# A change to a kernel

A Trainium2 kernel in raw Bass. Each change is traced through the code before it is run; then its result is given, and at the end why.

## The inputs

From the reference program:

~~~python
D_MODEL = 2048
BATCH = 1
SEQ = 256
DEPTH = 1
CHUNK = 64
Q_BLOCK = 128
SSM_WIDTH = 1024
SSM_GROUP = 16
SSM_GROUPS = SSM_WIDTH // SSM_GROUP
SSM_STATE = 64
ATTN_WIDTH = 1024
N_HEADS = 8
HEAD_DIM = ATTN_WIDTH // N_HEADS // 2
V_DIM = 2 * HEAD_DIM
IN_WIDTH = SSM_WIDTH + 3 * ATTN_WIDTH + 2 * D_MODEL
_FF_RAW = -(-8 * D_MODEL // 3)
D_FF = -(-_FF_RAW // 256) * 256
N_BUCKETS = 32
MAX_DISTANCE = 128
RMS_EPS = 1e-6
SUBLN_EPS = 1e-5
DEPTH_2 = 2
CONV_DIM = 512
CONV_K = 3
MLA_HEADS = 8
QK_NOPE = 128
QK_ROPE = 64
QK_HEAD = QK_NOPE + QK_ROPE
V_DIM_2 = 128
MLA_DIM = MLA_HEADS * V_DIM_2
Q_LORA = 512
KV_LORA = 256
ROPE_THETA = 10000.0
RWKV_HEADS = 8
RWKV_N = 64
RWKV_DIM = RWKV_HEADS * RWKV_N
DECAY_LORA = 64
A_LORA = 64
RWKV_SHIFT_SIZES = (RWKV_DIM, DECAY_LORA, RWKV_DIM, RWKV_DIM, A_LORA)
RWKV_SHIFT_DIM = 3 * RWKV_DIM + DECAY_LORA + A_LORA
RWKV_GN_EPS = 64e-5
MIX_DIM = CONV_DIM + MLA_DIM + RWKV_DIM
IN_TOTAL = sum(IN_SIZES)
LN_EPS = 1e-5
def setup_inputs(seed=0):
    out = dict(first_inputs(seed))
    for name, value in second_inputs(seed + 1).items():
        if name != "x":
            out[name + "_2"] = value
    return out
def setup_inputs(seed=0):
    import zlib
    import numpy as np
    out = dict(_drawn_inputs(seed))
    spreads = {}
    factors = {'norm1_w': 2.839,
     'lam_re': 64.0,
     'lam_im': 33.704,
     'log_step': 23.081,
     'ssm_b_re': 45.528,
     'ssm_b_im': 45.331,
     'ssm_c_re': 47.096,
     'ssm_c_im': 47.136,
     'b_glu': 8.0,
     'q_norm_w': 5.386,
     'k_norm_w': 5.582,
     'lambda_k1': 2.677,
     'lambda_k2': 4.225,
     'subln_w': 5.797,
     'norm2_w': 3.679,
     'q_norm_g_2': 8.0,
     'kv_norm_g_2': 8.0,
     'rwkv_w0_2': 3.111,
     'rwkv_w2_2': 5.172,
     'rwkv_k_k_2': 64.0,
     'rwkv_k_a_2': 5.894,
     'rwkv_gn_g_2': 46.576,
     'rwkv_gn_b_2': 48.081}
    for name, (base, spread) in spreads.items():
        noise = np.random.default_rng([zlib.crc32(name.encode()), seed]).standard_normal(out[name].shape)
        drawn = base * np.exp(spread * noise) if base else spread * noise
        out[name] = __import__('jax').numpy.asarray(drawn.astype(out[name].dtype))
    for name, factor in factors.items():
        out[name] = (out[name] * factor).astype(out[name].dtype)
    return out
~~~

## The kernel

This version passes the check below. Parts that the changes do not touch are left out, as marked.

~~~python
from contextlib import ExitStack
import numpy as np
import concourse.bass as bass
from concourse import mybir
F32 = mybir.dt.float32
F32R = mybir.dt.float32r
I32 = mybir.dt.int32
ALU = mybir.AluOpType
ACT = mybir.ActivationFunctionType
AXX = mybir.AxisListType.X
MUL, ADD, SUB, MAX = ALU.mult, ALU.add, ALU.subtract, ALU.max
T = 256
NEG = -1.0e30
MAGIC = 12582912.0
INV2PI = 0.15915494309189535
TWOPI = 6.283185
C1, C2, C3 = 6.28125, 0.0019350051879882812, 3.0199159819567e-07
DECAY = -0.6065306597126334
ARENA = 52900
BUCKETS = [(0, 165, 15), (165, 192, 14), (192, 210, 13), (210, 224, 12), (224, 233, 11), (233, 240, 10),
           (240, 244, 9), (244, 248, 8), (248, 249, 7), (249, 250, 6), (250, 251, 5), (251, 252, 4),
           (252, 253, 3), (253, 254, 2), (254, 255, 1), (255, 256, 0), (256, 257, 17), (257, 258, 18),
           (258, 259, 19), (259, 260, 20), (260, 261, 21), (261, 262, 22), (262, 263, 23), (263, 267, 24),
           (267, 271, 25), (271, 278, 26), (278, 287, 27), (287, 301, 28), (301, 319, 29), (319, 346, 30),
           (346, 383, 31)]
MATS = ["ident", "flip", "bd", "ones", "si", "eye", "lv01", "lv23", "lv45", "causal", "rot"]
COLS = ["eps6", "eps5", "epsg", "halfpi", "sgn", "nsgn", "par0", "par1", "half0", "half1", "freq"]
NFIRST = 128 * 4 + 3 * T + len(COLS)
NCONST = NFIRST + 128 * (len(MATS) - 4)
def constants():
    s, t = np.meshgrid(np.arange(128), np.arange(128), indexing="ij")
    row, low = s % 64, t % 64
    m = {
        "ident": s == t, "flip": s + t == 127, "bd": s // 64 == t // 64, "ones": s >= 0,
        "si": np.where(t < 64, row < low, row <= low), "eye": row == low,
        "causal": np.where(t <= s, 0.0, NEG),
        "rot": np.where((s == t + 32) & (t % 64 < 32), -1.0, 0.0) + np.where((s == t - 32) & (t % 64 >= 32), 1.0, 0.0),
    }
    for n in (0, 2, 4):
        b = np.where(t < 64, 1 << n, 2 << n)
        m[f"lv{n}{n + 1}"] = (row // (2 * b) == low // (2 * b)) & (row % (2 * b) < b) & (low % (2 * b) >= b)
    p = np.arange(128)
    top = p < 64
    c = {
        "eps6": 1e-6 + 0.0 * p, "eps5": 1e-5 + 0.0 * p, "epsg": 64e-5 + 0.0 * p, "halfpi": np.pi / 2 + 0.0 * p,
        "sgn": np.where(top, -1.0, 1.0), "nsgn": np.where(top, 1.0, -1.0),
        "par0": (p // 16) % 2 == 0, "par1": (p // 16) % 2 == 1, "half0": top, "half1": ~top,
        "freq": 10000.0 ** (-2.0 * (p % 32) / 64.0),
    }
    rows = [np.broadcast_to(np.arange(T), (128, T)), np.broadcast_to(np.arange(2 * T) % 64 != 0, (128, 2 * T))]
    parts = [m[k] for k in MATS[:4]] + rows + [c[k][:, None] for k in COLS] + [m[k] for k in MATS[4:]]
    return np.ascontiguousarray(np.concatenate([np.asarray(x, np.float32) for x in parts], axis=1))
class Marks:
    def __init__(self, sem, *names):
        self.sem, self.per, self.made_so_far = sem, len(names), 0
        self.at = {n: i + 1 for i, n in enumerate(names)}
    def __call__(self, name, turn=0):
        return self.sem, self.per * turn + self.at[name]
    def made(self, name, turn=0):
        self.made_so_far += 1
        assert self.made_so_far == self.per * turn + self.at[name], (name, turn)
        return self.sem
class Job:
    def __init__(self, name, W, pieces, KT, home, tokens=False, first=0):
        self.name, self.W, self.pieces, self.KT = name, W, pieces, KT
        self.home, self.tokens, self.first = home, tokens, first
class Pace:
    def __init__(self, ends):
        self.ends, self.t, self.due, self.cap = ends, 0, 0.0, 0
    def go(self, n):
        a, self.t = self.t, max(self.t, min(self.t + n, self.cap))
        return range(a, self.t)
    def share(self, w):
        self.due += w
        n = int(self.due + 1e-6)
        self.due -= n
        return self.go(n)
    def until(self, name):
        return self.go(max(self.ends[name] - self.t, 0))
    def limit(self, name):
        self.cap, self.due = self.ends[name], 0.0
HEADS = ((0, 1, 4, 5), (2, 3, 6, 7))
DIFF_TURNS = (("S", 0), ("T", 0), ("OS", 0), ("T", 1), ("O", 1), ("N", 0),
              ("S", 2), ("T", 2), ("OS", 2), ("T", 3), ("O", 3), ("N", 1))
MLA_TURNS = tuple((x, u) for u in range(4) for x in "STO")
RWKV_SHARES = [2, 2, 5, 1, 1.5, 1, 1.5, 1.5, 0.75] + [0.75, 1.25] * 5 + [1, 1.5, 0.75, 0.75, 0.75, 1, 1.5, 1, 3]
def rwkv_turns():
    for i in range(len(RWKV_SHARES) + 1):
        for c in range(2):
            if 0 <= i - c < len(RWKV_SHARES):
                yield c, i - c, RWKV_SHARES[i - c]
def v3(a, n):
    return a.rearrange("p (a b) -> p a b", a=n)
def flat(a):
    return a.rearrange("p a b -> p (a b)")
def pair(x, i):
    return flat(x[:, 2 * i:2 * i + 2, :])
def build(nc, A, out):
    with ExitStack() as ctx:
        program(nc, A, out, ctx)
def program(nc, A, out, ctx):
    def sem(name):
        return ctx.enter_context(nc.semaphore(name))
    def marks(name, *names):
        return Marks(sem(name), *names)
    arena = ctx.enter_context(nc.sbuf_tensor("arena", [128, ARENA], F32))
    base = nc.lookup_mloc(arena).addr
    posi = ctx.enter_context(nc.sbuf_tensor("posi", [128, T], I32))
    bank_ = [ctx.enter_context(nc.psum_tensor(f"bank{i}", [128, 512], F32)) for i in range(8)]
    B = [b[:, :] for b in bank_]
    toep = nc.dram_tensor("toep", (8, 512), F32, kind="Internal").ap()
    kept = nc.dram_tensor("kept", (2, 2, 128, 2048), F32, kind="Internal").ap()
    at = [0]
    def place(name, n, kind=F32):
        o = at[0]
        at[0] += -(-n // 8) * 8
        assert at[0] <= ARENA, (name, at[0])
        return nc.alloc_sbuf_tensor_at(name, [128, n], kind, offset=base + 4 * o)
    def alloc(name, n):
        return place(name, n)[:, :]
    class Pair:
        def __init__(self, name, n):
            self.h, self.l = place(name + "_hi", n, F32R), place(name + "_lo", n, F32R)
        def hi(self, a, b):
            return self.h[:, a:b]
        def lo(self, a, b):
            return self.l[:, a:b]
        def hi_f(self, a, b):
            return self.h[:, a:b].bitcast(F32)
        def lo_f(self, a, b):
            return self.l[:, a:b].bitcast(F32)
        def tile(self, k):
            return self.hi(256 * k, 256 * k + 256), self.lo(256 * k, 256 * k + 256)
    cst = alloc("cst", NCONST)
    M = {k: cst[:, 128 * i:128 * i + 128] for i, k in enumerate(MATS[:4])}
    M.update({k: cst[:, NFIRST + 128 * i:NFIRST + 128 * i + 128] for i, k in enumerate(MATS[4:])})
    iota, reset = cst[:, 512:512 + T], cst[:, 512 + T:512 + 3 * T]
    K = {k: cst[:, 512 + 3 * T + i:512 + 3 * T + i + 1] for i, k in enumerate(COLS)}
    ident, eye, halves = M["ident"], M["eye"][:, 0:64], cst[:, 512 + 3 * T + COLS.index("half0"):512 + 3 * T + COLS.index("half0") + 2]
    LV = [M[f"lv{n // 2 * 2}{n // 2 * 2 + 1}"][:, 64 * (n % 2):64 * (n % 2) + 64] for n in range(6)]
    pcol = alloc("pcol", 256)
    omu = alloc("omu", 32)
    xt = v3(alloc("xt", 4096), 2)
    XX = Pair("XX", 4096)
    RAW, PARTS = 4, 3
    raw = [alloc(f"raw{i}", 1024) for i in range(RAW)]
    wp = [Pair(f"wp{i}", 1024) for i in range(PARTS)]
    sqr = [alloc(f"sqr{i}", 512) for i in range(2)]
    rsd = alloc("rsd", 256)
    lamc = alloc("lamc", 8)
    dg, ss, bns, mv, rs = rsd, alloc("ss", 8), alloc("bns", 48), alloc("mv", 8), alloc("rs", 8)
    PHASE = at[0]
    at[0] = (ARENA - 384) // 8 * 8
    prow = [alloc("prow0", 128), alloc("prow1", 128)]
    first_row = alloc("first_row", 128)
    PC, rows_, nrow = {"norm1": 0}, [], 16
    def param(key, pieces):
        nonlocal nrow
        n = pieces[0][0]
        if nrow // 128 != (nrow + n - 1) // 128:
            nrow = 128
        for m, c, vec in pieces:
            rows_.append((prow[nrow // 128][nrow % 128:nrow % 128 + m, c:c + vec.shape[0] // m],
                          vec.rearrange("(a b) -> a b", a=m)))
        PC[key] = nrow
        nrow += n
    def col(key, i=0):
        return pcol[:, PC[key] + i:PC[key] + i + 1]
    param("norm2", [(16, 0, A["norm2_w"][0])])
    param("bglu", [(8, 0, A["b_glu"][0])])
    param("ssmd", [(8, 0, A["ssm_d"][0])])
    param("qw", [(1, 0, A["q_norm_w"][0]), (1, 64, A["q_norm_w"][0])])
    param("kw", [(1, 0, A["k_norm_w"][0]), (1, 64, A["k_norm_w"][0])])
    param("subln", [(1, 0, A["subln_w"][0])])
    for l in range(2):
        mu = A["rwkv_mu_2"][l]
        param(f"mu{l}", [(4, 0, mu[0:512])])
        param(f"muk{l}", [(4, 0, mu[576:1088])])
        param(f"muv{l}", [(4, 0, mu[1088:1600])])
        param(f"muw{l}", [(1, 0, mu[512:576]), (1, 64, mu[1600:1664])])
        assert PC[f"muw{l}"] == PC[f"mu{l}"] + 12
    for k, n, vec in (("w0", 4, A["rwkv_w0_2"]), ("a0", 4, A["rwkv_a0_2"]), ("kk", 4, A["rwkv_k_k_2"]),
                      ("ka", 4, A["rwkv_k_a_2"]), ("gng", 4, A["rwkv_gn_g_2"]), ("gnb", 4, A["rwkv_gn_b_2"]),
                      ("rk", 4, A["rwkv_r_k_2"].rearrange("l a b -> l (a b)")),
                      ("conv", 12, A["conv_w_2"].rearrange("l a b -> l (a b)")), ("qg", 4, A["q_norm_g_2"]),
                      ("kvg", 2, A["kv_norm_g_2"]), ("lng", 16, A["ln_g_2"]), ("lnb", 16, A["ln_b_2"])):
        param(f"{k}0", [(2 * n, 0, vec.rearrange("l a -> (l a)"))])
        PC[f"{k}1"] = PC[f"{k}0"] + n
    assert nrow <= 256
    at[0] = PHASE
    sgsA, vM, uT = v3(alloc("sgsA", 2048), 8), v3(alloc("vM", 2048), 2), v3(alloc("uT", 2048), 8)
    QK = at[0]
    qT, kT = alloc("qT", 2048), alloc("kT", 2048)
    halves_heads = lambda a: a.rearrange("p (t h s) -> p t h s", t=2, h=8)
    qh, kh = halves_heads(qT), halves_heads(kT)
    yT = uT
    SCR = at[0]
    cf = [alloc(f"cf{i}", 32) for i in range(19)]
    (LR, LI, dt, th, mag, n_, f, tmp, sn, cs, abr, abi, den, nr, fr, fi, t1_, t2_, fa) = cf
    lam, step = [alloc("lam0", 128), alloc("lam1", 128)], alloc("step", 64)
    X1, X2 = v3(alloc("X1", 1024), 8), v3(alloc("X2", 1024), 8)
    BP = [alloc("BP0", 1024), alloc("BP1", 1024)]
    BT = [alloc(f"BT{i}", 256) for i in range(2)]
    CT = [v3(alloc(f"CT{i}", 384), 3) for i in range(2)]
    qkn = alloc("qkn", 64)
    UNITS = at[0]
    br, bi, m1, m2, m3, m4 = [alloc(f"sb{i}", 512) for i in range(6)]
    tb, tbl, lamv, lt = alloc("tb", 32), alloc("tbl", 384), v3(alloc("lamv", 256), 4), alloc("lt", 128)
    at[0] = UNITS
    sets = [{k: alloc(f"u_{k}{i}", n) for k, n in (("fr", 512), ("co", 512), ("si", 512), ("zi", 1024), ("z", 1024), ("p", 1024))}
            for i in range(2)]
    at[0] = SCR
    sga, sgsB = v3(alloc("sga", 4096), 16), v3(alloc("sgsB", 2048), 8)
    AFTER = at[0]
    aT = v3(alloc("aT", 2048), 8)
    Hb = v3(alloc("Hb", 2048), 8)
    nrm = [(alloc(f"nsq{i}", 512), alloc(f"nsd{i}", 512)) for i in range(2)]
    DE = [(alloc(f"dE0{i}", 384), alloc(f"dE1{i}", 384), alloc(f"dpT{i}", 384), alloc(f"dst{i}", 16)) for i in range(2)]
    at[0] = QK
    YP = Pair("YP", 2048)
    at[0] = AFTER
    MM = Pair("MM", 4096)
    sig = [alloc(f"sig{i}", 512) for i in range(2)]
    def sgs(c):
        return (sgsA, sgsB)[c // 2][:, 4 * (c % 2):4 * (c % 2) + 4, :]
    at[0] = PHASE
    FF = Pair("FF", 44 * T)
    gt = [alloc(f"gt{i}", 512) for i in range(4)]
    at[0] = (ARENA - 1024) // 8 * 8
    ang, nn, cosT, sinT = alloc("ang", T), alloc("nn", T), alloc("cosT", T), alloc("sinT", T)
    at[0] = (ARENA - 1024) // 8 * 8
    csq = alloc("csq", 2 * T)
    at[0] = PHASE
    mixT = v3(flat(xt), 16)
    kpe = alloc("kpe", T)
    LAYER = at[0]
    w2a2 = alloc("w2a2", 512)
    rx, kx, vx = v3(alloc("rx", 1024), 4), v3(alloc("kx", 1024), 4), v3(alloc("vx", 1024), 4)
    rg, wa = v3(alloc("rg", 1024), 4), alloc("wa", T)
    ckv, cq = v3(alloc("ckv", 512), 2), v3(alloc("cq", 1024), 4)
    mg, cu = v3(alloc("mg", 2048), 8), v3(alloc("cu", 1024), 4)
    cy = mixT[:, 0:4, :]
    LOCAL = at[0]
    RB, wide = [], []
    for c in range(2):
        wide.append(alloc(f"r_AQ{c}", 1024))
        b = {k: alloc(f"r_{k}{c}", 512) for k in ("sg", "a", "t0", "kk", "kp", "kb", "y", "bon")}
        b["cum"], b["t1"] = wide[c][:, 0:512], wide[c][:, 512:1024]
        b["AR"], b["PB"], b["PK"] = alloc(f"r_AR{c}", 1024), alloc(f"r_PB{c}", 1536), flat(mixT[:, 4 + 4 * c:8 + 4 * c, :])
        b["wc"], b["rn"], b["rv"] = alloc(f"r_wc{c}", 8), alloc(f"r_rn{c}", 8), alloc(f"r_rv{c}", 8)
        b["AQ"] = wide[c]
        b["bti"], b["kti"], b["bh"], b["kh"], b["Vt"], b["KH"] = b["a"], b["sg"], b["kb"], b["kk"], b["y"], b["kp"]
        b["LA"], b["LB"], b["X"], b["XT"], b["P"] = b["t0"], b["kk"], b["a"], b["sg"], b["kb"]
        b["AU"] = [pair(rx, c), pair(kx, c)]
        b["FT"], b["ST"], b["yo"], b["v"] = b["t0"], b["kk"], b["kb"], b["a"]
        RB.append(b)
    at[0] = LAYER
    MXr, MXc = Pair("MXr", 1024), Pair("MXc", 1024)
    at[0] = LOCAL
    qn, kn = v3(alloc("qn", 2048), 8), v3(alloc("kn", 2048), 8)
    vM2 = v3(alloc("vM2", 2048), 2)
    qp = v3(alloc("qp", 1024), 4)
    rtmp, kp2 = alloc("rtmp", 512), alloc("kp2", T)
    ME = [(alloc(f"mP{i}", 384), alloc(f"mpT{i}", 384), alloc(f"mst{i}", 8)) for i in range(2)]
    OWN = at[0]
    CQ, CK = Pair("CQ", 1024), Pair("CK", 512)
    at[0] = OWN
    MXa = Pair("MXa", 2048)
    at[0] = LOCAL
    xr, lng, lnb = v3(alloc("xr", 4096), 2), alloc("lng", 2048), alloc("lnb", 2048)
    jobs = []
    def add(name, W, pieces, KT, home, **kw):
        jobs.append(Job(name, W, pieces, KT, home, **kw))
    def cols(name, n, W, c0, KT, home, **kw):
        for c in range(n):
            add(f"{name}{c}", W, [(c0 + 512 * c, 512)], KT, home, **kw)
    w1 = A["w_in"][0]
    cols("u", 2, w1, 0, 16, "AV")
    cols("q", 2, w1, 1024, 16, "AA", tokens=True)
    cols("k", 2, w1, 2048, 16, "AA", tokens=True)
    cols("v", 2, w1, 3072, 16, "AV", tokens=True)
    cols("gs", 4, w1, 4096, 16, "AA")
    cols("ga", 4, w1, 6144, 16, "AA")
    cols("glu", 2, A["w_glu"][0], 0, 8, "AA")
    cols("pa", 4, A["w_proj_attn"][0], 0, 8, "VV")
    cols("ps", 4, A["w_proj_ssm"][0], 0, 8, "VV")
    cols("wo", 4, A["w_out"][0], 0, 16, "VV", tokens=True)
    for c in range(11):
        add(f"fg{c}", A["w_ffn_gate"][0], [(512 * c, 512)], 16, "AA")
        add(f"fu{c}", A["w_ffn_up"][0], [(512 * c, 512)], 16, "VV")
    cols("fd", 4, A["w_ffn_down"][0], 0, 44, "VV", tokens=True)
    for l in range(2):
        W, Wq, Wk = A["w_in_2"][l], A["w_uq_2"][l], A["w_ukv_2"][l]
        add(f"misc{l}", W, [(4416, 64), (5504, 64), (2816, 64), (2816, 64), (2560, 256)], 16, "VA")
        for name, c, home in (("rk", 4480, "VV"), ("rv", 4992, "VV"), ("rr", 3904, "VV"), ("cq", 2048, "AV"),
                              ("rg", 5568, "AA"), ("cc", 512, "AV"), ("ch", 1024, "VV"), ("cg", 1536, "AA"),
                              ("mg0", 2880, "AA")):
            add(f"{name}{l}", W, [(c, 512)], 16, home)
        add(f"pq{l}", Wq, [(192 * i + 128, 64) for i in range(8)], 4, "AV")
        for c in range(2):
            add(f"nq{c}{l}", Wq, [(192 * (4 * c + i), 128) for i in range(4)], 4, "AV")
        for c in range(2):
            add(f"kn{c}{l}", Wk, [(256 * (4 * c + i), 128) for i in range(4)], 2, "AV")
        for c in range(2):
            add(f"vn{c}{l}", Wk, [(256 * (4 * c + i) + 128, 128) for i in range(4)], 2, "AV", tokens=True)
        for name, c, home in (("mg1", 3392, "AA"), ("cb", 0, "VV")):
            add(f"{name}{l}", W, [(c, 512)], 16, home)
        for c in range(4):
            add(f"xo{c}{l}", A["w_out_2"][l], [(512 * c, 512)], 16, "VV", first=12, tokens=True)
    STEP, PIECE, ENDS, OF, NA, NV, na, nv, filled = [], [], {}, {}, {}, {}, 0, 0, [0] * RAW
    for i, j in enumerate(jobs):
        j.banks = (0, 1) if i % 2 == 0 else (2, 3)
        for m in range(0, j.KT, 2):
            k, p = (j.first + m) % j.KT, len(PIECE)
            filled[p % RAW] += 16 * len(j.pieces)
            PIECE.append((j, k, filled[p % RAW], m + 2 == j.KT))
            STEP += [(j, k, p, 0, m == 0), (j, k + 1, p, 1, False)]
        OF[j.name], ENDS[j.name], j.over = j, len(STEP), len(PIECE)
        j.freed = []
        for h in j.home:
            na, nv = na + (h == "A"), nv + (h == "V")
            j.freed.append((h, na if h == "A" else nv))
        NA[j.name], NV[j.name] = na, nv
    NP = len(PIECE)
    s_raw = [sem(f"s_raw{i}") for i in range(RAW)]
    s_ones, s_cst, s_pos, s_n1, s_par = sem("s_ones"), sem("s_cst"), sem("s_pos"), sem("s_n1"), sem("s_par")
    s_x = [sem("s_x0"), sem("s_x1")]
    s_s5, s_at, s_tp, s_hb, s_lora, s_out = (sem("s_s5"), sem("s_at"), sem("s_tp"), sem("s_hb"), sem("s_lora"),
                                             sem("s_out"))
    s_c5 = sem("s_c5")
    s_kept, s_gb, s_xr = sem("s_kept"), sem("s_gb"), [sem(f"s_xr{c}") for c in range(4)]
    s_hi, s_lo, s_mm = sem("s_hi"), sem("s_lo"), sem("s_mm")
    s_evA, s_evV, s_fence = sem("s_evA"), sem("s_evV"), sem("s_fence")
    EV = {"A": s_evA, "V": s_evV}
    def freed(j, i):
        h, n = OF[j].freed[i]
        return EV[h], n
    def emptied(e, name):
        e.wait_ge(s_evA, NA[name])
        e.wait_ge(s_evV, NV[name])
    def over(name):
        return s_mm, OF[name].over
    XQ, XS, XA, XD = marks("x_sq", "q"), marks("x_sum", "s"), marks("x_root", "s"), marks("x_diag", "r", "d")
    XTR, NH, NL, LY = marks("x_turn", "t"), marks("x_hi", "h"), marks("x_lo", "l"), marks("ln_y", "y")
    LNS, LNR, LX, YT = marks("ln_stat", "b"), marks("ln_mv", "m", "r"), marks("ln_x", "x"), marks("y_tok", "m", "b")
    LNA, OA, OUT = marks("ln_root", "s"), marks("out_a", "a"), marks("out_v", "o")
    RSA, RSV = marks("rstd_a", "s"), marks("rstd_v", "r")
    NST, NHI, NLV = marks("n_st", "s"), marks("n_hi", "h"), marks("n_lo", "l")
    PCP, PCV, ZERO = marks("pc_t", "c1", "c2"), marks("pc_v", "c1", "c2", "fix"), marks("zero", "z")
    SSP, SLT, SA = marks("ssm_p", "x"), marks("ssm_t", "lam"), marks("ssm_a", "dt", "mag", "fa", "cs")
    SV = marks("ssm_v", "li", "th", "tmp", "n1", "n2", "f1", "f2", "f3", "f4", "f5", "t2", "den", "rd", "nr", "u2",
               "fr0", "v2", "fi0", "fi", "re2", "re", "im2", "im", "bp")
    BPJ, CPJ, WTR = marks("bproj", "b"), marks("cproj", "c"), marks("wtr", "t")
    TA, WT, GEL = marks("turn_a", "p", "w", "co"), marks("wt", "w"), marks("gelu", "g")
    TU, ROT, YV = marks("turn_v", "fr", "st"), marks("rot", "z", "zi"), marks("ssm_y", "y")
    SCN = marks("scan", "s", "si", "co")
    DP, DA, DB, DN = marks("tbl", "t"), marks("dn_sq", "q"), marks("dn_t", "t"), marks("dn_v", "n")
    DQ, DR, DC = marks("dn_root", "s"), marks("dn_rec", "r"), marks("dn_c", "c")
    def qk_block(m):
        x = qT if m < 4 else kT
        return x[:, 512 * (m % 4):512 * (m % 4) + 512]
    DL, DLA = marks("lam_v", "l1", "l2", "l3", "lam", "hb"), marks("lam_a", "e")
    SC, EXP, TR, PT, OVP = marks("sc", "m0", "m1"), marks("exp", "e0", "e1"), marks("ptr", "t"), marks("pT", "p"), marks("pv", "o")
    DS = marks("soft", "mx0", "mx1", "rc0", "rc1", "lm", "e1", "p")
    OE, OSD, OQ, ONP, ONV = marks("o_a", "o"), marks("o_sd", "s"), marks("o_sq", "q"), marks("o_t", "n"), marks("o_v", "r", "o")
    YSA, YSV, ASA, ASV = marks("y_hi", "h"), marks("y_lo", "l"), marks("a_hi", "h"), marks("a_lo", "l")
    GV, GA, YSL = marks("glu_v", "g"), marks("glu_hi", "h"), marks("glu_lo", "l")
    GSP, MSA, MSV = marks("m_p", "a"), marks("m_hi", "h"), marks("m_lo", "l")
    FSA, FSV = marks("f_hi", "h"), marks("f_lo", "l")
    ROV, ROA = marks("ang_v", "c", "f", "n1", "n2", "c1", "c2", "c3", "s", "m"), marks("ang_a", "sin", "abs", "cos")
    MV, MA = marks("misc_v", "w1", "w2"), marks("misc_a", "t")
    SH, CH, CG = marks("shift", "a", "b", "c", "d"), marks("conv", "a", "b", "c"), marks("cgate", "g")
    BXA, BXV, RXA, RXV = marks("c_hi", "h"), marks("c_lo", "l"), marks("r_hi", "h"), marks("r_lo", "l")
    CQA, CQP = marks("c_sq", "q0", "q1", "k0"), marks("c_sum", "q", "k")
    RPE, RV_, RPO = marks("rope_t", "r"), marks("rope_v", "a", "d"), marks("rope_p", "c")
    MSC, MEX, MTR, MPT, MOV = marks("msc", "s"), marks("mexp", "e"), marks("mtr", "t"), marks("mpT", "p"), marks("mpv", "o")
    MS = marks("msoft", "mx", "ms", "rc", "p")
    MOE, MXA, MXV = marks("mo_v", "o"), marks("mo_hi", "h"), marks("mo_lo", "l")
    RT = [marks(f"rw_t{c}", "l1", "l2", "kk", "kr", "rk", "vt", "pb0", "pb1", "ta", "tb", "pk0", "pk1", "tk", "L0", "q",
                "p1", "xx1", "xt1", "p2", "xx2", "xt2", "p3", "xx3", "xt3", "p4", "xx4", "xt4", "p5", "xt5",
                "au0", "au1", "rf0", "rf1", "s0", "s1", "s2", "y0", "y1", "mean", "var", "vr") for c in range(2)]
    RV = [marks(f"rw_v{c}", "cum", "sg", "t1", "mx", "rt", "kp0", "kp", "kk", "kb", "rr", "bti", "bh", "rk", "bon",
                "pb0", "pb1", "la", "pk0", "pk1", "x0", "q", "xx1", "xt1", "xx2", "xt2", "xx3", "xt3", "xx4", "xt4", "xt5",
                "au1", "rp0", "ft0", "rp1", "ft1", "s0", "s1", "s2", "yc", "rv", "g1", "g2", "out") for c in range(2)]
    RA = [marks(f"rw_a{c}", "sg", "a", "n", "em", "ec", "ew", "ei", "vt", "ta", "tb", "tk", "p1", "p2", "p3", "p4", "p5",
                "au0", "y0", "y1", "sd") for c in range(2)]
    RG = [marks(f"rw_p{c}", "kk0", "t0", "at", "kti", "kh", "xt0", "m1", "m2", "m3", "m4", "m5", "ft", "v") for c in range(2)]
    NORM = {"cq0": (0, 2, 0), "ck0": (2, 1, 1), "cq1": (3, 2, 2), "ck1": (5, 1, 3)}
    def normed(key, m):
        return NLV("l", NORM[key][0] + m)
    def slot_of(p):
        return p % RAW, p % PARTS
    wide3 = lambda a, n, m: a.unsqueeze(1).broadcast_to([128, n, m])
    c4 = lambda a: a.rearrange("p (c t) -> p c t", c=4)
    v2 = lambda a: a.rearrange("p (c t) -> p c t", c=2)
    n4 = lambda a: a.rearrange("p (n s) -> p n s", n=4)
    n8 = lambda a: a.rearrange("p (n s) -> p n s", n=8)
    q4 = lambda a: a.rearrange("p (q n s) -> p q n s", q=2, n=4)
    by_chunk = lambda a: a.rearrange("p (n h s) -> p n h s", n=4, h=2)
    blk = ctx.enter_context(nc.Block())
    @blk.sync
    def _(e):
        e.dma_start(cst[:, 0:NFIRST], A["consts"][:, 0:NFIRST]).then_inc(s_ones, 16)
        for h in range(2):
            for t in range(2):
                c = slice(1024 * h, 1024 * h + 1024)
                e.dma_start(xt[:, t, c], A["x"][0, 128 * t:128 * t + 128, c]).then_inc(s_x[h], 16)
        def weights(p):
            j, k, _, _ = PIECE[p]
            r = p % RAW
            if p >= RAW:
                e.wait_ge(s_lo, p - RAW + 1)
            dst, o = raw[r].rearrange("p (t c) -> p t c", t=2), 0
            for c, w in j.pieces:
                src = j.W[128 * k:128 * k + 256, c:c + w].rearrange("(t p) c -> p t c", p=128)
                e.dma_start(dst[:, :, o:o + w], src).then_inc(s_raw[r], 16)
                o += w
        for p in range(4):
            weights(p)
        for i, name in enumerate(("lam_re", "lam_im")):
            e.dma_start(lam[i][0:32, :], A[name][0].rearrange("(n q) p -> n (q p)", q=2)).then_inc(s_s5, 16)
        e.dma_start(step, A["log_step"][0].partition_broadcast(128)).then_inc(s_s5, 16)
        for d, name in ((br, "ssm_b_re"), (bi, "ssm_b_im")):
            src = A[name][0].rearrange("(n q) p c -> q p n c", q=2)
            for q in range(2):
                e.dma_start(d[64 * q:64 * q + 64, :].rearrange("p (n c) -> p n c", n=32), src[q]).then_inc(s_s5, 16)
        cv = lambda n: A[n][0].rearrange("g c p -> (g c) p").rearrange("(i q) p -> q i p", q=128)
        for p in range(4, NP):
            if p == 6:
                for d, name in ((X1, "ssm_c_re"), (X2, "ssm_c_im")):
                    for q in range(2):
                        e.dma_start(d[:, :, 64 * q:64 * q + 64], cv(name)).then_inc(s_c5, 16)
            elif p == 8:
                e.dma_start(posi[:, :], A["positions_2"][0].partition_broadcast(128)).then_inc(s_pos, 16)
                e.dma_start(cst[:, NFIRST:NCONST], A["consts"][:, NFIRST:NCONST]).then_inc(s_cst, 16)
            for l, name in enumerate(("fd3", "xo30")):
                if p == OF[name].over + 3:
                    e.wait_ge(*over(name))
                    e.dma_start(w2a2[0:64, :], A["rwkv_w2_2"][l]).then_inc(s_lora, 16)
                    e.dma_start(w2a2[64:128, :], A["rwkv_a2_2"][l]).then_inc(s_lora, 16)
            weights(p)
        for m in range(8):
            c, t = m // 2, m % 2
            e.wait_ge(*OUT("o", m))
            e.dma_start(out[0, 128 * t:128 * t + 128, 512 * c:512 * c + 512], xr[:, t, 512 * c:512 * c + 512]).then_inc(s_out, 16)
        e.wait_ge(s_out, 16 * 8)
    @blk.tensor
    def _(e):
        at, taken = Pace(ENDS), {}
        def bank(b, s, value):
            if b in taken:
                e.wait_ge(*taken[b])
            taken[b] = (s, value)
        def mm(o, lhsT, rhs, start, stop):
            return e.matmul(o, lhsT, rhs, start=start, stop=stop, skip_group_check=True)
        def operand(j, k):
            n, l = j.name[:-1], j.name[-1]
            if j.name == "u0" and k % 2 == 0:
                e.wait_ge(*NL("l", k // 2))
            elif j.name == "fg0" and k % 2 == 0:
                e.wait_ge(*NL("l", 8 + k // 2))
            elif j.name == "glu0" and k % 2 == 0:
                e.wait_ge(*YSV("l", k // 2))
            elif j.name == "pa0" and k % 2 == 0:
                e.wait_ge(*ASV("l", k // 2))
# ... lines 466 to 484 left out
        def moving(j, k):
            n = j.name
            if n[:3] == "glu":
                return YP.tile(k)
            if n[:2] == "pa":
                return XX.tile(8 + k)
            if n[:2] == "wo":
                return MM.tile(k)
            if n[:2] == "fd":
                return FF.tile(k)
            if n[:2] in ("nq", "pq"):
                return CQ.tile(k)
            if n[:2] in ("kn", "vn"):
                return CK.tile(k)
            if n[:2] == "xo":
                return MXc.tile(k) if k < 4 else MXa.tile(k - 4) if k < 12 else MXr.tile(k - 12)
            return XX.tile(k)
# ... lines 502 to 526 left out
        def main(steps):
            for t in steps:
                step(t)
        def ones(b, x, first, last):
            mm(B[b][:, 0:256], M["ones"], x[:, 0:256], first, False)
            return mm(B[b][:, 0:256], M["ones"], x[:, 256:512], False, last)
# ... lines 533 to 549 left out
        def entered(stage):
            for g in range(10):
                if g < 8:
                    turned_x(stage, g)
                if g > 1:
                    main(at.go(2))
# ... lines 556 to 574 left out
        def s_weights(i):
            bank(7, *WT("w", i))
            e.wait_ge(*SV("bp"))
            e.wait_ge(*SSP("x"))
            e.transpose(B[7][:, 0:128], BP[0][:, 128 * i:128 * i + 128], ident)
            e.transpose(B[7][:, 128:256], BP[1][:, 128 * i:128 * i + 128], ident)
            e.transpose(B[7][:, 256:384], X1[:, i, :], ident)
            e.transpose(B[7][:, 384:512], X2[:, i, :], ident).then_inc(WTR.made("t", i), 1)
        def s_result(t):
            i, r = t // 2, 2 * (t % 2)
            if r == 0:
                bank(6, *YV("y", i))
            e.wait_ge(*SCN("co", t))
            u = sets[t % 2]
            for m, (w, x, part) in enumerate(((0, "zi", 0), (1, "zi", 1), (2, "p", 1), (1, "p", 0))):
                for k in range(2):
                    c = 32 * (r + k)
                    last = mm(B[6][c:c + 32, 0:256], CT[i % 2][:, w, c:c + 32], u[x][:, 512 * k + 256 * part:512 * k + 256 * part + 256],
                              m == 0, m == 3)
            last.then_inc(CPJ.made("c", t), 1)
# ... lines 595 to 625 left out
        def d_scores(c, u):
            h, k = HEADS[c][u], 2 * u + c
            if k == 0:
                e.wait_ge(*DC("c", 7))
                e.wait_ge(*DL("hb"))
            for m in range(2):
                b, rw = B[4 + m], slice(64 * m, 64 * m + 64)
                bank(4 + m, *EXP(f"e{m}", k))
                mm(b[:, 0:128], qh[rw, 0, h, :], kh[rw, 0, h, :], True, False)
                mm(b[:, 0:128], M["flip"], Hb[:, h, 128:256], False, False)
                mm(b[:, 128:384], qh[rw, 1, h, :], kh[rw, :, h, :], False, False)
                mm(b[:, 128:384], M["flip"], Hb[:, h, :], False, True).then_inc(SC.made(f"m{m}", k), 1)
        def turned(b, P, s, release):
            bank(b, *release)
            for i in range(3):
                tr = e.transpose(B[b][:, 128 * i:128 * i + 128], P[:, 128 * i:128 * i + 128], ident)
            tr.then_inc(s, 1)
        def attended(b, V, h, pT, o, first, s):
            mm(B[b][:, o:o + 256], V[:, 0, 128 * h:128 * h + 128], pT[:, 0:256], first, False)
            mm(B[b][:, o + 128:o + 256], V[:, 1, 128 * h:128 * h + 128], pT[:, 256:384], False, True).then_inc(s, 1)
# ... lines 646 to 680 left out
        def r_stage(l, c, i):
            X, a, b = RB[c], 4 + 2 * c, 5 + 2 * c
            P_, V_, A_, G_ = RT[c], RV[c], RA[c], RG[c]
            AR, AQ, Vt, KH = n8(X["AR"]), n8(X["AQ"]), n8(X["Vt"]), n8(X["KH"])
            PB, PK = X["PB"].rearrange("p (q n k s) -> p q n k s", q=2, n=4, k=3), q4(X["PK"])
            FT, ST, AU = n8(X["FT"]), n8(X["ST"]), [n4(x) for x in X["AU"]]
            half = (slice(0, 64), slice(64, 128))
            def blocks(z, left, right):
                for m in range(8):
                    w = slice(64 * m, 64 * m + 64)
                    for h in half:
                        r_ = right[h, w] if right is not None else ident[h, h]
                        last = mm(B[z][h, w], left[h, w], r_, m == 0, m == 7)
                return last
            def by_token(z, x):
                for n in range(4):
                    last = mm(B[z][:, 2 * n:2 * n + 2], x[:, 128 * n:128 * n + 128], halves, n == 0, n == 3)
                return last
            def by_channel(z, x):
                for n in range(4):
                    for q in range(2):
                        last = mm(B[z][half[q], 128 * n:128 * n + 128], x[:, 2 * n + q:2 * n + q + 1].broadcast_to([128, 64]),
                                  ident, n == 0, n == 3)
                return last
            def turned(z, tile):
                for n in range(4):
                    tr = e.transpose(B[z][:, 128 * n:128 * n + 128], tile(n), ident)
                return tr
            def crossed(src, k0, k1):
                bank(a, *V_(k0, l))
                bank(b, *V_(k1, l))
                for n in range(4):
                    for h in range(2):
                        for q in range(2):
                            m = 2 * n + h
                            last = mm(B[(a, b)[q]][half[h], 128 * n:128 * n + 128], src[half[q], 64 * m:64 * m + 64],
                                      AR[half[q], m, :], n == 0, n == 3)
                            if n == 3 and h == 1:
                                last.then_inc(P_.made((k0, k1)[q], l), 1)
            if i == 0:
# ... lines 721 to 725 left out
                for j in range(2):
                    for key, z, h in (("l1", a, half[0]), ("l2", b, half[1])):
                        w = 128 * (2 * c + j)
                        last = mm(B[z][:, 256 * j:256 * j + 256], w2a2[h, w:w + 128], wa[h, :], j == 0, j == 1)
                        if j:
                            last.then_inc(P_.made(key, l), 1)
# ... lines 732 to 853 left out
            elif i == 27:
                bank(a, *V_("g1", l))
                e.wait_ge(*V_("rv", l))
                by_channel(a, X["rv"]).then_inc(P_.made("vr", l), 1)
                main(at.until(f"rg{l}"))
        e.wait_ge(s_cst, 16)
        for l in range(2):
# ... lines 861 to 877 left out
            for i in range(3):
                n = 2 if i < 2 else 1
                x = pair(qp, i) if i < 2 else kpe
                bank(4 + i, *RV_("a", 3 * l + i))
                mm(B[4 + i][:, 0:256 * n], M["rot"], x, True, True).then_inc(RPE.made("r", 3 * l + i), 1)
# ... lines 883 to 918 left out
    def _(e):
        at = Pace(ENDS)
        tt, ts, stt = e.tensor_tensor, e.tensor_scalar, e.scalar_tensor_tensor
        def lo(d, src, hi):
            return tt(d, src, hi, SUB)
        def split(p):
            r, q = slot_of(p)
            e.wait_ge(s_hi, p + 1)
            lo(wp[q].lo(0, 1024), raw[r], wp[q].hi_f(0, 1024)).then_inc(s_lo, 1)
        def evac(j):
            n, l = j.name[:-1], j.name[-1]
            b = [B[x] for x in j.banks]
            if n not in ("gs", "ga", "glu", "rg", "cg", "mg0", "mg1") and n[:2] != "fg":
                e.wait_ge(*over(j.name))
            if n in HOME:
# ... lines 934 to 977 left out
            elif n == "misc":
                l = int(l)
                p = b[0][:, 0:256]
                ts(wa, p, omu[:, 16 * l + 12:16 * l + 13], None, MUL).then_inc(MV.made("w1", l), 1)
                e.wait_ge(*MV("w1", l))
                stt(out=wa[:, 1:256], in0=p[:, 0:255], scalar=col(f"muw{l}"), in1=wa[:, 1:256], op0=MUL, op1=ADD).then_inc(MV.made("w2", l), 1)
                e.tensor_copy(kpe, b[0][:, 256:512]).then_inc(s_evV, 1)
            elif n in ("rk", "rv", "rr"):
                z = ("rk", "rv", "rr").index(n)
# ... lines 987 to 1032 left out
        def main(steps):
            for t in steps:
                j, _, p, i, _ = STEP[t]
                if i:
                    if p + 3 < NP and not (t + 1 == ENDS[j.name] and j.name in ("wo3", "xo30")):
                        split(p + 3)
                    if t + 1 == ENDS[j.name]:
                        evac(j)
# ... lines 1041 to 1062 left out
        HOME = {"u": uT}
        at.limit("gs2")
        def roots(stage):
            e.wait_ge(*XQ("q", 8 * stage + 7))
            e.tensor_reduce(rs[:, 0:2], v3(ss, 2), AXX, ADD).then_inc(XS.made("s", stage), 1)
            e.wait_ge(*XA("s", stage))
            e.reciprocal(rs[:, 2:4], rs[:, 2:4]).then_inc(XD.made("r", stage), 1)
            e.wait_ge(*XD("r", stage))
            for t in range(2):
                last = ts(dg[:, 128 * t:128 * t + 128], ident, rs[:, 2 + t:3 + t], None, MUL)
            last.then_inc(XD.made("d", stage), 1)
        def rest_of_x(stage, g):
            n, b, w = 8 * stage + g, B[4 + g % 4], slice(512 * g, 512 * g + 512)
            e.wait_ge(*NH("h", n))
            if stage < 2:
                for k in range(2):
                    w = slice(512 * g + 256 * k, 512 * g + 256 * k + 256)
                    last = stt(out=XX.lo(w.start, w.stop), in0=b[:, 256 * k:256 * k + 256], scalar=col(("norm1", "norm2")[stage], 2 * g + k),
                               in1=XX.hi_f(w.start, w.stop), op0=MUL, op1=SUB)
            else:
                last = lo(XX.lo(w.start, w.stop), b if stage == 2 else sqr[g % 2], XX.hi_f(w.start, w.stop))
            last.then_inc(NL.made("l", n), 1)
# ... lines 1085 to 1117 left out
        e.wait_ge(*DL("l1"))
        e.tensor_reduce(lamc[:, 0:2], v3(lt, 2), AXX, ADD).then_inc(DL.made("l2"), 1)
        e.wait_ge(*SV("th"))
        ts(n_, th, INV2PI, MAGIC, MUL, ADD).then_inc(SV.made("n1"), 1)
# ... lines 1122 to 1184 left out
        def turn(t):
            u, F = sets[t % 2], f[:, 2 * t:2 * t + 2]
            if t > 1:
                e.wait_ge(*TA("co", t - 2))
            for k in range(2):
                last = ts(u["fr"][:, 256 * k:256 * k + 256], iota, F[:, k:k + 1], MAGIC, MUL, ADD)
            last.then_inc(TU.made("fr", t), 1)
        def rest(t):
            u = sets[t % 2]
            e.wait_ge(*TA("p", t))
            e.wait_ge(*TU("fr", t))
            stt(out=u["fr"], in0=u["fr"], scalar=MAGIC, in1=u["si"], op0=SUB, op1=SUB).then_inc(TU.made("st", t), 1)
        def s_result(t):
            if t % 2:
                i = t // 2
                e.wait_ge(*CPJ("c", t))
                stt(out=yT[:, i, :], in0=uT[:, i, :], scalar=col("ssmd", i), in1=B[6][:, 0:256], op0=MUL, op1=ADD).then_inc(YV.made("y", i), 1)
        two = lambda a: v3(a, 2)
        four = lambda a: a.rearrange("p (k r t) -> p k r t", k=2, r=2)
        e.wait_ge(s_tp, 16)
# ... lines 1205 to 1207 left out
        for t in range(16):
            u = sets[t % 2]
            frames = lambda key: v3(u[key], 2).unsqueeze(2).broadcast_to([128, 2, 2, 256])
            frame = lambda key, k: u[key][:, 256 * k:256 * k + 256].unsqueeze(1).broadcast_to([128, 2, 256])
            if t < 15:
# ... lines 1213 to 1251 left out
        for m in range(10):
            if m < 8:
                x = v3(qk_block(m), 8)
                tt(x, x, qkn[:, 8 * m:8 * m + 8].unsqueeze(2).broadcast_to([128, 8, 64]), MUL).then_inc(DN.made("n", m), 1)
            if m > 1:
# ... lines 1257 to 1342 left out
        def r_stage(l, c, i):
            X, a, b = RB[c], B[4 + 2 * c], B[5 + 2 * c]
            P_, V_, A_, G_ = RT[c], RV[c], RA[c], RG[c]
            AR, AQ, LA = n8(X["AR"]), n8(X["AQ"]), n8(X["LA"])
            PB, PK = X["PB"].rearrange("p (q n k s) -> p q n k s", q=2, n=4, k=3), q4(X["PK"])
            rc, kc, vc = pair(rx, c), pair(kx, c), pair(vx, c)
            def own(x, key, j):
                return x[:, 256 * j:256 * j + 256], col(f"{key}{l}", 2 * c + j)
# ... lines 1351 to 1412 left out
            elif i == 20:
                e.wait_ge(*G_("ft", l))
                R = X["AR"].rearrange("p (n h a s) -> p n h a s", n=4, h=2, a=2)
# ... lines 1416 to 1430 left out
            elif i == 27:
# ... lines 1432 to 1440 left out
                last.then_inc(V_.made("g2", l), 1)
                main(at.until(f"rg{l}"))
                e.wait_ge(*V_("g2", l))
                e.wait_ge(s_evA, NA[f"rg{l}"])
                tt(pair(mixT, 6 + c), X["yo"], pair(rg, c), MUL).then_inc(V_.made("out", l), 1)
        e.wait_ge(s_cst, 16)
        for l in range(2):
# ... lines 1448 to 1544 left out
    def _(e):
        at = Pace(ENDS)
        def act(o, x, func, bias=0.0, scale=1.0):
            return e.activation(o, x, func, bias=bias, scale=scale)
        def hi(d, src):
            return act(d, src, ACT.Copy)
        def split(p):
            r, q = slot_of(p)
            e.wait_ge(s_raw[r], PIECE[p][2])
            if p >= PARTS:
                e.wait_ge(s_mm, p - PARTS + 1)
            hi(wp[q].hi(0, 1024), raw[r]).then_inc(s_hi, 1)
        def squares(stage, at_, i, x):
            n = 8 * stage + i
            if n > 1:
                e.wait_ge(*XQ("q", n - 2))
            e.activation(sqr[i % 2], x, ACT.Square, bias=0.0, scale=1.0, accum_out=ss[:, at_:at_ + 1]).then_inc(XQ.made("q", n), 1)
        def roots(stage):
            e.wait_ge(*XS("s", stage))
            act(rs[:, 2:4], rs[:, 0:2], ACT.Sqrt, bias=K["eps6"], scale=1.0 / 2048).then_inc(XA.made("s", stage), 1)
# ... lines 1565 to 1583 left out
        def evac(j):
# ... lines 1585 to 1611 left out
            elif n in ("gs", "ga"):
                for i in range(2):
                    d = pair(sgs(int(l)), i) if n == "gs" else pair(sga, 2 * int(l) + i)
                    act(d, b[i], ACT.Sigmoid).then_inc(s_evA, 1)
            elif n in ("rg", "mg0", "mg1"):
                for i in range(2):
                    act(pair(rg, i) if n == "rg" else pair(mg, 2 * int(n[2]) + i), b[i], ACT.Silu).then_inc(s_evA, 1)
            elif n == "cg":
                e.wait_ge(*CH("c", 4 * int(l) + 3))
# ... lines 1621 to 1653 left out
            elif n == "misc":
                e.wait_ge(*MV("w2", int(l)))
                act(wa[0:64, :], wa[0:64, :], ACT.Tanh).then_inc(MA.made("t", int(l)), 1)
                act(flat(ckv), b[1], ACT.Copy).then_inc(s_evA, 1)
            elif n == "cb":
# ... lines 1659 to 1661 left out
        def main(steps):
            for t in steps:
                j, _, p, i, _ = STEP[t]
                if i:
                    if p + 3 < NP:
                        split(p + 3)
                    if t + 1 == ENDS[j.name]:
                        evac(j)
        def root(b, D, eps, ev):
            act(rsd[:, 0:256], B[b][:, 0:256], ACT.Sqrt, bias=eps, scale=1.0 / D).then_inc(RSA.made("s", ev), 1)
# ... lines 1672 to 1686 left out
        HOME = {"u": uT}
# ... lines 1688 to 1726 left out
        def angle(t):
            u = sets[t % 2]
            if t > 1:
                e.wait_ge(*SCN("si", t - 2))
            for k in range(2):
                last = act(u["si"][:, 256 * k:256 * k + 256], iota, ACT.Identity, scale=f[:, 2 * t + k:2 * t + k + 1])
            last.then_inc(TA.made("p", t), 1)
        def turn(t):
            u = sets[t % 2]
            e.wait_ge(*TU("st", t))
            act(u["si"], u["fr"], ACT.Sin, scale=-TWOPI)
            act(u["fr"], u["fr"], ACT.Abs).then_inc(TA.made("w", t), 1)
            e.wait_ge(*TA("w", t))
            if t > 1:
                e.wait_ge(*SCN("co", t - 2))
            act(u["co"], u["fr"], ACT.Sin, scale=-TWOPI, bias=K["halfpi"]).then_inc(TA.made("co", t), 1)
        def s_weights(i):
            ct = flat(CT[i % 2])
            e.wait_ge(*WTR("t", i))
            if i > 1:
                e.wait_ge(*CPJ("c", 2 * i - 3))
            act(BT[i % 2], B[7][:, 0:256], ACT.Copy)
            act(ct[:, 0:256], B[7][:, 256:512], ACT.Copy)
            act(ct[:, 256:384], B[7][:, 256:384], ACT.Copy, scale=-1.0).then_inc(WT.made("w", i), 1)
# ... lines 1751 to 1776 left out
        def d_scores(c, u):
            k = 2 * u + c
            st = DE[c][3]
            for m in range(2):
                mx, sm, E, b = st[:, 4 * m:4 * m + 2], st[:, 4 * m + 2:4 * m + 4], DE[c][m], B[4 + m]
                e.wait_ge(*DS(f"mx{m}", k))
                e.activation(E[:, 0:128], b[:, 0:128], ACT.Exp, bias=mx[:, 0:1], scale=1.0, accum_out=sm[:, 0:1])
                e.activation(E[:, 128:384], b[:, 128:384], ACT.Exp, bias=mx[:, 1:2], scale=1.0,
                             accum_out=sm[:, 1:2]).then_inc(EXP.made(f"e{m}", k), 1)
# ... lines 1786 to 1836 left out
        def r_stage(l, c, i):
            X, a, b = RB[c], B[4 + 2 * c], B[5 + 2 * c]
            P_, V_, A_, G_ = RT[c], RV[c], RA[c], RG[c]
# ... lines 1840 to 1861 left out
            elif i == 5:
# ... lines 1863 to 1867 left out
                PB = X["PB"].rearrange("p (q n k s) -> p n q k s", q=2, n=4, k=3)
# ... lines 1869 to 1886 left out
            elif i == 27:
                main(at.until(f"rg{l}"))
        for l in range(2):
            at.limit(f"mg0{l}")
# ... lines 1891 to 1941 left out
            e.wait_ge(*LNR("m", l))
            act(rs[:, 4:6], v3(mv[:, 0:4], 2)[:, :, 1], ACT.Sqrt, bias=K["eps5"], scale=1.0).then_inc(LNA.made("s", l), 1)
            if l == 0:
                at.limit("mg01")
# ... lines 1946 to 1951 left out
    def _(e):
        at = Pace(ENDS)
# ... lines 1954 to 2014 left out
        def r_stage(l, c, i):
            X = RB[c]
            P_, V_, A_, G_ = RT[c], RV[c], RA[c], RG[c]
            AR = n8(X["AR"])
            LT = X["PB"].rearrange("p (q n k s) -> p q n k s", q=2, n=4, k=3)[:, :, :, 0, :]
            def mask(lev):
                tt(q4(X["LB"] if lev % 2 else X["LA"]), LT, LV[lev].unsqueeze(1).unsqueeze(1).broadcast_to([128, 2, 4, 64]),
                   MUL).then_inc(G_.made(f"m{lev}", l), 1)
# ... lines 2023 to 2055 left out
            elif i == 27:
                main(at.until(f"rg{l}"))
        e.wait_ge(s_cst, 16)
        for l in range(2):
# ... lines 2060 to 2072 left out
            for i in range(3):
                n, turn = 2 if i < 2 else 1, 3 * l + i
                x, d = (pair(qp, i), pair(qp, i)) if i < 2 else (kpe, kp2)
                w3 = lambda a: a.rearrange("p (n t) -> p n t", n=n)
                e.wait_ge(*RPE("r", turn))
# ... lines 2078 to 2109 left out
INS = ["x", "norm1_w", "w_in", "lam_re", "lam_im", "log_step", "ssm_b_re", "ssm_b_im", "ssm_c_re", "ssm_c_im", "ssm_d",
# ... lines 2111 to 2115 left out
def kernel(**inputs):
# ... lines 2117 to 2122 left out
    for name, a in arrays.items():
        aps[name] = nc.dram_tensor(name, a.shape, mybir.dt.from_np(a.dtype), kind="ExternalInput").ap()
    out = nc.dram_tensor("result", (1, 256, 2048), F32, kind="ExternalOutput").ap()
# ... lines 2126 to 2129 left out
~~~

## The check

Each version is built for the chip and then run in the instruction-level simulator with its race detector on. The run must end, and the outputs must be finite and agree with the reference within bounds. A version can fail by a data race, a semaphore race, a deadlock, NaN or inf, wrong values, a read of memory that it has not written, or a refusal by the build. The simulator fills memory that was never written with NaN and refuses most reads of bytes that still belong to an earlier tile. The race detector takes semaphore waits and drains, with what follows from them, as order. Queue order serves between TensorE's matmuls and transposes, except in the row-tile case below; on another engine it does not order a compute instruction's write after an earlier compute instruction's read, whatever the distance. It also counts as data races, when nothing orders them, two engines on one PSUM bank and 32-partition quadrant, reads included; two matmuls from different row tiles of one tiling mode into one bank and quadrant; and two Pool instructions in which different Q7 cores both read or both write the same 16 partitions, the cores being counted from each operand's start partition. A wait on an engine's compute instruction covers its earlier compute instructions. Most reads of SBUF or PSUM bytes last written under another tensor's name are refused, padding included.

## Change 1, to the kernel above

~~~diff
--- before.py
+++ after.py
@@ -116,6 +116,9 @@
         at[0] += -(-n // 8) * 8
         assert at[0] <= ARENA, (name, at[0])
         return nc.alloc_sbuf_tensor_at(name, [128, n], kind, offset=base + 4 * o)
+    def like_the_parts():
+        at[0] += (PARTS_AT - at[0]) % 512
+        return at[0]
     def alloc(name, n):
         return place(name, n)[:, :]
     class Pair:
@@ -144,12 +147,13 @@
     XX = Pair("XX", 4096)
     RAW, PARTS = 4, 3
     raw = [alloc(f"raw{i}", 1024) for i in range(RAW)]
+    PARTS_AT = at[0]
     wp = [Pair(f"wp{i}", 1024) for i in range(PARTS)]
     sqr = [alloc(f"sqr{i}", 512) for i in range(2)]
     rsd = alloc("rsd", 256)
     lamc = alloc("lamc", 8)
     dg, ss, bns, mv, rs = rsd, alloc("ss", 8), alloc("bns", 48), alloc("mv", 8), alloc("rs", 8)
-    PHASE = at[0]
+    PHASE = like_the_parts()
     at[0] = (ARENA - 384) // 8 * 8
     prow = [alloc("prow0", 128), alloc("prow1", 128)]
     first_row = alloc("first_row", 128)
@@ -232,11 +236,10 @@
     csq = alloc("csq", 2 * T)
     at[0] = PHASE
     mixT = v3(flat(xt), 16)
-    kpe = alloc("kpe", T)
     LAYER = at[0]
     w2a2 = alloc("w2a2", 512)
     rx, kx, vx = v3(alloc("rx", 1024), 4), v3(alloc("kx", 1024), 4), v3(alloc("vx", 1024), 4)
-    rg, wa = v3(alloc("rg", 1024), 4), alloc("wa", T)
+    rg, wa, kpe = v3(alloc("rg", 1024), 4), alloc("wa", T), alloc("kpe", T)
     ckv, cq = v3(alloc("ckv", 512), 2), v3(alloc("cq", 1024), 4)
     mg, cu = v3(alloc("mg", 2048), 8), v3(alloc("cu", 1024), 4)
     cy = mixT[:, 0:4, :]
@@ -262,7 +265,7 @@
     qp = v3(alloc("qp", 1024), 4)
     rtmp, kp2 = alloc("rtmp", 512), alloc("kp2", T)
     ME = [(alloc(f"mP{i}", 384), alloc(f"mpT{i}", 384), alloc(f"mst{i}", 8)) for i in range(2)]
-    OWN = at[0]
+    OWN = like_the_parts()
     CQ, CK = Pair("CQ", 1024), Pair("CK", 512)
     at[0] = OWN
     MXa = Pair("MXa", 2048)
~~~

### Trace

1. Hunks in order.
 - (a) Adds `like_the_parts()`, which moves the allocation cursor up to an offset congruent to `PARTS_AT` modulo 512 words.
 - (b) Records `PARTS_AT` before `wp`, and sets `PHASE = like_the_parts()`.
 - (c) Removes `kpe` from in front of `LAYER` and allocates it after `wa`. `w2a2`, `rx`, `kx`, `vx`, `rg`, `wa`, `MXr`, `MXc` move with `LAYER`.
 - (d) Aligns `OWN`, the start of `CQ`, `CK`, `MXa`.
 - No semaphore, bank, shape or engine instruction changes.

2. Python first. `like_the_parts` reads `PARTS_AT` as a closure variable, and both calls come after its assignment. `kpe` is still bound before the engine blocks use it. The names resolve.

3. Head of the arena, in words: cst 2192, pcol to 2448, omu to 2480, xt to 6576, XX to 14768, raw to 18864 = `PARTS_AT`. Then wp to 25008, sqr to 26032, rsd to 26288, and five small buffers (80 words) to 26368, the old `PHASE`. (18864 - 26368) % 512 = 176, so the new `PHASE` is 26544.

4. Does everything still fit below the fixed tail? The tail is `ang`, `nn`, `cosT`, `sinT` at 51872, 52128, 52384, 52640, `csq` at 51872 to 52384, and `prow0` at 52512.
 - SCR = 26544 + 6144 + 4096 = 36784. UNITS = 36784 + 6368 = 43152. `sets` takes 2 x 4608 and ends at 52368: 144 words short of `prow0`, 16 short of `cosT`.
 - AFTER = 42928. `DE` ends at 51408. MM ends at 51120 and `sig` at 52144.
 - FF ends at 49072, `gt` at 51120.
 - All are under ARENA 52900, and no parameter row is reached.

5. The tail overlaps grow. Old `sets` ended at 52192, covering `ang` and part of `nn`; new `sets` covers more of `nn`, still not `cosT`. Old `sig[1]` ended at 51968, inside `ang`; the new one reaches 52144, so 16 words of `nn` are new. Can that be unordered? The old layout already needed order between `sig[1]` and `ang`. The `ROV` names run c, f, n1, n2, suggesting `nn` is computed from `ang`, which would put it behind that order. The lines that write `nn` are left out, so this is a small residual risk. `cosT`, which has to live on, is untouched.

6. `kpe` now lies at PHASE+4864 to 5120. LAYER-relative: w2a2 0..512, rx..vx to 3584, rg to 4608, wa to 4864, kpe to 5120, so `ckv` stays at PHASE+5120 and LOCAL at PHASE+9728. Does `MXr` or `MXc` now land on `kpe`? They take LAYER+0..2048 and 2048..4096; both stop before it. Their overlaps with w2a2, rx, kx, vx, rg are the same LAYER-relative as before.

7. Against FF, LAYER buffers sit 256 words lower. `w2a2` is filled after `e.wait_ge(*over(name))` for `fd3`, and again for `xo30`. `kpe` is written by `e.tensor_copy(kpe, b[0][:, 256:512])` after `e.wait_ge(*over(j.name))` for misc, whose matmuls follow the fd ones on TensorE; the Trainium skill says matmuls complete in program order. So every FF read has ended. That copy also defines `kpe` under its own name before the rot matmul reads it; its width is the unchanged 256.

8. OWN: LOCAL = 36272; qn, kn, vM2, qp, rtmp, kp2, ME end at 45760. (18864 - 45760) % 512 = 240, so OWN = 46000. CK ends at 49072 and MXa at 50096. RB is 2 x 7704 words and ends at 51680, below 51872.

9. Do CQ, CK, MXa meet different RWKV buffers? Relative to LOCAL, RB[1] has a 9240..9752, t0 to 10264, kk to 10776, kp to 11288, kb to 11800, y to 12312, bon to 12824, AR to 13848. CQ moves from 9488..11536 to 9728..11776: a, t0, kk, kp, kb both times. CK moves from 11536..12560 to 11776..12800: kb, y, bon both times. MXa ends at 13824 instead of 13584, both inside AR. No new buffer is met; only more words of the same ones. The waits in front of the CQ writes are partly in unprinted lines. MXa against CQ and CK keeps its relative layout, and `lnb` ends at LOCAL+8192, below OWN's 9728.

10. Padding gaps of 176 and 240 words are named by no tensor, so nothing reads them there. Tensor starts remain multiples of 8 words, satisfying element alignment.

11. Weighing: space closes with room, no live buffer gains a neighbour, and `kpe` is initialised in a private place. The riskiest new access is `sig[1]` over 16 words of `nn`, supported by the earlier overlap of `sig[1]` with `ang`; the riskiest moved one, `kpe`, is closed by `e.wait_ge(*over(j.name))`. The forecast is a pass.

Verdict before the run: it passes the check (chance of passing: 90 in 100).

### Result

The version passed the check. It also gave the right result on a Trainium2 chip.

## Why change 1 passed

A near version read memory that it had not written, or went out of bounds:

~~~text
RuntimeError: Attempt to read data for sbuf tensor csq_166 (id: 125) accessed memory that's potentially conflicting with
  - r_rv1_205 (line 118, 
~~~

From that version to this one:

~~~diff
--- before.py
+++ after.py
@@ -237,9 +237,8 @@
     at[0] = PHASE
     mixT = v3(flat(xt), 16)
-    kpe = alloc("kpe", T)
-    LAYER = like_the_parts()
+    LAYER = at[0]
     w2a2 = alloc("w2a2", 512)
     rx, kx, vx = v3(alloc("rx", 1024), 4), v3(alloc("kx", 1024), 4), v3(alloc("vx", 1024), 4)
-    rg, wa = v3(alloc("rg", 1024), 4), alloc("wa", T)
+    rg, wa, kpe = v3(alloc("rg", 1024), 4), alloc("wa", T), alloc("kpe", T)
     ckv, cq = v3(alloc("ckv", 512), 2), v3(alloc("cq", 1024), 4)
     mg, cu = v3(alloc("mg", 2048), 8), v3(alloc("cu", 1024), 4)
~~~

The place that decides is the top of the RWKV buffers under `csq`, which starts at word (52900 - 1024)//8*8 = 51872. The line that keeps them apart is `LAYER = at[0]`, with `kpe` moved behind `wa`. `LAYER` equals `PHASE` = 26544, `LOCAL` = 26544 + 5120 + 4608 = 36272, and the two sets of 7704 words end at 51680, 192 words below `csq`.

In the near version `kpe` ends at 26800. `LAYER = like_the_parts()` then adds 256 words to reach 27056. `LOCAL` becomes 36528 and the sets end at 51936, 64 words inside `csq`. The last 8 words, 51928 to 51936, are `r_rv1`, the very name in the message. By the same count `r_PB1` reaches 51912, so it overlaps too, but the printed message is cut before any further name.

The deciding rule comes from the check: most reads of bytes last written under another tensor's name are refused. The message shows it for `csq`. The instructions that read `csq` are left out, so which read met it is not known.

The move of `kpe` holds on the printed lines: it is written by `e.tensor_copy(kpe, ...)` after the misc matmuls, behind all `fd` matmuls.

The trace in hindsight. The forecast was right. Step 8 decided it: RB "ends at 51680, below 51872", the bound the near version crosses at 51936. Step 10 is false: it says gaps of "176 and 240 words are named by no tensor". The 240 words, 45760 to 46000, are `LOCAL`+9488 to 9728, inside `r_a1` (9240 to 9752). Only the 176-word gap is free. Step 11 is false in "a private place": `kpe`, words 31408 to 31664, shares bytes with `uT` (30640 to 32688) and `FF`; the wait in step 7 protects it, not privacy. The doubt of step 5 over 16 words of `nn`, and the unprinted waits of step 9, rested on left-out lines; the passing run settles both for the simulator, and the chip's result was right.

To carry over. When a change aligns or moves the start of stacked buffers laid out by hand, recount the last end of every stack against each buffer pinned at the arena's tail, not only against the arena's size; here 256 added words crossed a 192-word margin.
